# A change to a kernel

A Trainium2 kernel in Tile for eight cores. Each change is traced through the code before it is run; then its result is given, and at the end why.

## The inputs

From the reference program:

~~~python
D_MODEL = 1024
BATCH = 1
SEQ = 512
DEPTH = 2
N_EVEN = (DEPTH + 1) // 2
N_ODD = DEPTH // 2
A_HEADS = 8
A_HEAD_DIM = 64
IDX_HEADS = 4
IDX_DIM = 64
TOPK_MAX = 256
Q_BLOCK = 128
B_HEADS = 4
B_DK = 64
B_DV = 128
GLA_RANK = 16
GLA_TAU = 16.0
GLA_CHUNK = 64
C_WIDTH = D_MODEL
CONV_WIDTH = 31
REL_BUCKETS = 32
REL_MAX_EXACT = 16
REL_MAX_DIST = 128
EPS = 1e-6
A_W = A_HEADS * A_HEAD_DIM
B_KW = B_HEADS * B_DK
B_VW = B_HEADS * B_DV
EVEN_SPLIT = [A_W, A_W, A_W, A_W,
              IDX_HEADS * IDX_DIM, IDX_DIM, IDX_HEADS,
              B_KW, B_KW, B_VW, B_VW, GLA_RANK]
EVEN_COLS = int(sum(EVEN_SPLIT))
ODD_SPLIT = [C_WIDTH, C_WIDTH, C_WIDTH]
ODD_COLS = int(sum(ODD_SPLIT))
MIX_W = A_W + B_VW
kernel_name = "hybrid_dsa_gla_conformer_block"
_drawn_inputs = setup_float32
def setup_float32(seed: int = 0) -> dict:
    key = jax.random.key(0)
    ks = jax.random.split(key, 20)
    f32 = jnp.float32
    nrm = lambda k, shape, s: jax.random.normal(k, shape, f32) * s
    return {
        "x": nrm(ks[0], (BATCH, SEQ, D_MODEL), 1.0),
        "rel_bias": nrm(ks[1], (REL_BUCKETS, A_HEADS), 0.5),
        "norm_even": 1.0 + nrm(ks[2], (N_EVEN, D_MODEL), 0.02),
        "w_in_even": nrm(ks[3], (N_EVEN, D_MODEL, EVEN_COLS), D_MODEL ** -0.5),
        "w_gla_lr": nrm(ks[4], (N_EVEN, GLA_RANK, B_KW), GLA_RANK ** -0.5),
        "b_gla_lr": nrm(ks[5], (N_EVEN, B_KW), 0.1),
        "gla_norm": 1.0 + nrm(ks[6], (N_EVEN, B_DV), 0.02),
        "w_out_even": nrm(ks[7], (N_EVEN, MIX_W, D_MODEL), MIX_W ** -0.5),
        "norm_odd": 1.0 + nrm(ks[8], (N_ODD, D_MODEL), 0.02),
        "w_in_odd": nrm(ks[9], (N_ODD, D_MODEL, ODD_COLS), D_MODEL ** -0.5),
        "conv_w": nrm(ks[10], (N_ODD, CONV_WIDTH, C_WIDTH), CONV_WIDTH ** -0.5),
        "conv_b": nrm(ks[11], (N_ODD, C_WIDTH), 0.02),
        "conv_ln_g": 1.0 + nrm(ks[12], (N_ODD, C_WIDTH), 0.02),
        "conv_ln_b": nrm(ks[13], (N_ODD, C_WIDTH), 0.02),
        "w_out_odd": nrm(ks[14], (N_ODD, C_WIDTH, D_MODEL), C_WIDTH ** -0.5),
        "norm_f": 1.0 + nrm(ks[15], (D_MODEL,), 0.02),
    }
def setup_float32(seed=0):
    import zlib
    import numpy as np
    out = dict(_drawn_inputs(seed))
    spreads = {}
    factors = {'norm_even': 2.949,
     'b_gla_lr': 2.97,
     'gla_norm': 6.568,
     'norm_odd': 6.336,
     'conv_b': 4.409,
     'conv_ln_g': 7.643,
     'conv_ln_b': 8.0,
     'norm_f': 2.864}
    for name, (base, spread) in spreads.items():
        noise = np.random.default_rng([zlib.crc32(name.encode()), seed]).standard_normal(out[name].shape)
        drawn = base * np.exp(spread * noise) if base else spread * noise
        out[name] = __import__('jax').numpy.asarray(drawn.astype(out[name].dtype))
    for name, factor in factors.items():
        out[name] = (out[name] * factor).astype(out[name].dtype)
    return out
def setup_inputs():
    return {k: jnp.asarray(v).astype(jnp.bfloat16) for k, v in setup_float32(0).items()}
~~~

## The kernel

This version passes the check below.

~~~python
import math
from contextlib import ExitStack
import numpy as np
import ml_dtypes
from concourse import mybir
import concourse.bass as bass
BF = mybir.dt.bfloat16
F32 = mybir.dt.float32
I16 = mybir.dt.int16
AF = mybir.ActivationFunctionType
OP = mybir.AluOpType
AX = mybir.AxisListType
ALL = ("core_a", "core_b", "hbm")
GRP = [list(range(8))]
EPS = 1e-6
NEG = -30000.0
def input_shard_spec():
    return {
        "x": (None, ALL, None),
        "conv_w": (None, None, ALL),
        "conv_b": (None, ALL),
    }
def _bucket(d):
    if d < 16:
        return d
    v = np.float32(np.log(np.float32(d) / np.float32(16))) / np.float32(math.log(8.0)) * np.float32(16)
    return min(16 + int(np.float32(v)), 31)
def _consts():
    cb = np.zeros((128, 343), np.float32)
    for j in range(2):
        cb[64 * j : 64 * j + 64, 0:64] = np.arange(64)[:, None] <= np.arange(64)[None, :]
    for hp in range(4):
        for j in range(2):
            for b in range(16):
                cb[32 * hp + 16 * j + b, 167 + 64 * j + 63 - b] = 1.0
    le = lambda t: -(np.arange(64)[:, None] <= np.asarray(t)[None, :]).astype(np.float32)
    t = np.arange(64)
    mid = np.array([15, 47])
    cb[:64, 64:128] = le(t) - le(mid[t // 32])
    cb[:64, 128:130] = le(mid)
    cb[:64, 130:132] = le([63, 63]) - le(mid)
    cb[:64, 132:134] = le([47, 47]) - le(mid)
    cb[:64, 134:135] = le([63])
    cb[:, 135:167] = np.tile(np.eye(32), (4, 1))
    oh = np.zeros((33, 1024), np.float32)
    for u in range(1024):
        d = 511 - u
        oh[32 if d < 0 else _bucket(d), u] = 1.0
    tab = np.zeros((8, 16), np.float32)
    for c in range(8):
        tab[c, :8] = np.arange(8) < c
        tab[c, 8] = 64 * c
        tab[c, 9] = 64 * c - 320
    b16 = lambda a: a.astype(ml_dtypes.bfloat16)
    return b16(cb), b16(oh), tab
def kernel(tc, ins, outs):
    nc = tc.nc
    V, S, G, T = nc.vector, nc.scalar, nc.gpsimd, nc.tensor
    out = outs[0]
    cb_np, oh_np, tab_np = _consts()
    cb_d = nc.inline_tensor(cb_np, name="kc_bf")
    oh_d = nc.inline_tensor(oh_np, name="kc_oh")
    tab_d = nc.inline_tensor(tab_np, name="kc_tab")
    rdram = nc.dram_tensor("relbias_tab", [8, 1024], BF)
    ET = mybir.EngineType
    def gated(inst, dep):
        tc.add_manual_dep(inst.ins, dep.name, mybir.DependencyInfo(mybir.DependencyClass.Sync, mybir.DependencyReason.DATA), reason="queue order")
    with tc.sbuf_pool(name="sb", bufs=1) as P, tc.sbuf_pool(name="sw", bufs=4) as PW, tc.psum_pool(name="psl", bufs=4) as PL, tc.psum_pool(
        name="psa", bufs=4
    ) as PA, tc.manual_schedule(engines={ET.PE, ET.SP, ET.Activation, ET.DVE, ET.Pool}), ExitStack() as es:
        TAGS = {"junk0": "jk", "junk1": "jk", "junk2": "jk"}
        for a, b in (
            ("xg", "thg"),
            ("xh", "tht"),
            ("rl0", "dc"),
            ("rl1", "dg_"),
            ("bias", "nn"),
            ("cp", "sc"),
            ("oh", "x1"),
            ("rsb", "pay"),
            ("xl", "hn1"),
            ("wgb", "vc"),
            ("az", "ln"),
            ("ez", "thl"),
            ("lz", "sl_"),
            ("nz", "xf"),
        ):
            TAGS[a] = TAGS[b] = "sh_" + a
        def st(shape, dt, name):
            if name in ("wk", "wv", "wq", "wqk", "wvb", "wga"):
                return PW.tile(shape, dt, name=name, tag="w8")
            return P.tile(shape, dt, name=name, tag=TAGS.get(name, name))
        def ps(shape, name, dt=F32):
            return PA.tile(shape, dt, name=name, tag="ps")
        def psl(shape, name, dt=F32):
            return PL.tile(shape, dt, name=name, tag="psl")
        kiA = st([64, 8, 64], F32, "kiA")
        kTA = st([128, 8, 256], BF, "kTA")
        vA = st([128, 4, 512], BF, "vA")
        kvA = st([128, 8, 260], BF, "kvA")
        h1x = [st([128, 8, 128], BF, f"h1{j}") for j in range(4)]
        rA = st([128, 8, 64], F32, "rA")
        rec = st([128, 8, 64], BF, "rec")
        recg = st([128, 8, 64], BF, "recg")
        y0 = st([128, 8, 256], BF, "y0")
        y1 = st([128, 8, 256], BF, "y1")
        RX = dict(kiA=kiA, kTA=kTA, vA=vA, kvA=kvA, rA=rA, rec=rec, recg=recg, y0=y0, y1=y1)
        RX.update({f"h1{j}": t for j, t in enumerate(h1x)})
        cc = es.enter_context(tc.collective(replica_groups=GRP, shared_outs=[t[:] for t in RX.values()], sems=len(RX)))
        SEM = dict(zip(RX, cc.sems))
        mhalf = st([128, 1], F32, "mhalf")
        V.memset(mhalf[:], -0.5)
        epsc = st([128, 1], F32, "epsc")
        V.memset(epsc[:], EPS)
        S.preload_act_table_set("natural_log_exp_and_others")
        x2 = st([128, 512], BF, "x2")
        nc.sync.dma_start(out=x2[0:64, :], in_=ins["x"][0, :, 0:512])
        S.dma_start(out=x2[64:128, :], in_=ins["x"][0, :, 512:1024])
        vecg = st([8, 128], BF, "vecg")
        S.dma_start(out=vecg[:], in_=ins["norm_even"][0].rearrange("(k p) -> k p", p=128))
        we = ins["w_in_even"][0].rearrange("(k p) n -> p k n", p=128)
        wkw = st([128, 8, 68], BF, "wkw")
        nc.sync.dma_start(out=wkw[:], in_=we[:, :, 2304:2372])
        wqi = st([128, 8, 256], BF, "wqi")
        nc.sync.dma_start(out=wqi[:], in_=we[:, :, 2048:2304])
        cb = st([128, 343], BF, "cb")
        S.dma_start(out=cb[:], in_=cb_d[:, :])
        wglr = st([17, 256], BF, "wglr")
        S.dma_start(out=wglr[0:16, :], in_=ins["w_gla_lr"][0])
        S.dma_start(out=wglr[16:17, :], in_=ins["b_gla_lr"][0:1, :])
        dif = st([128, 256], F32, "dif")
        G.iota(dif[:], [[1, 256]], base=0, channel_multiplier=-1, allow_small_or_imprecise_dtypes=True)
        tb = st([128, 256], F32, "tb")
        for u in range(2):
            sl = slice(64 * u, 64 * u + 64)
            G.iota(tb[sl, :], [[1, 256]], base=1 + 256 * u, channel_multiplier=0, allow_small_or_imprecise_dtypes=True)
        G.tensor_scalar(tb[:], tb[:], -(2.0 ** -110), None, OP.mult)
        idt = st([128, 128], BF, "idt")
        wz = st([128, 512], BF, "wz")
        V.memset(wz[:], 0.0)
        V.tensor_scalar(idt[:], dif[:, 0:128], 0.0, None, OP.is_equal)
        ident = idt[:]
        id32 = st([128, 128], F32, "id32")
        V.tensor_scalar(id32[:], dif[:, 0:128], 0.0, None, OP.is_equal)
        pairm = st([128, 2, 64], F32, "pairm")
        V.tensor_tensor(
            pairm[:], id32[:, 0:64].unsqueeze(1).to_broadcast([128, 2, 64]), id32[:, 64:128].unsqueeze(1).to_broadcast([128, 2, 64]), OP.add
        )
        ones32 = st([64, 128], F32, "ones32")
        V.memset(ones32[:], 1.0)
        def spin(n, name):
            p_ = ps([128, 512], "spin" + name)
            for i in range(n):
                T.matmul(p_[:], lhsT=wz[:, 0:128], rhs=wz[:], start=True, stop=True)
        spin(6, "0")
        pid = nc.sync.partition_id()
        tab = st([128, 16], F32, "tab")
        nc.sync.dma_start(out=tab[:], in_=tab_d[bass.ds(pid, 1), :].to_broadcast([128, 16]))
        relb = st([33, 8], BF, "relb")
        V.memset(relb[32:33, :], NEG)
        G.dma_start(out=relb[0:32, :], in_=ins["rel_bias"][:, :])
        oh = st([33, 1024], BF, "oh")
        G.dma_start(out=oh[:], in_=oh_d[:, :])
        i2 = st([128, 2, 2, 64], BF, "i2")
        i2l = i2[:, 0].rearrange("p a c -> p (a c)")
        i2u = i2[:, 1].rearrange("p a c -> p (a c)")
        tri = cb[:, 0:64]
        rev = cb[:, 167:343]
        cum = cb[0:64, 64:135]
        ones_k = st([128, 128], BF, "ones_k")
        V.memset(ones_k[:], 1.0 / 1024.0)
        def rms_scale(ss, name):
            pt = ps([128, 1], name + "_ps")
            T.matmul(pt[:], lhsT=pairm[:].rearrange("p a t -> p (a t)"), rhs=ss[:], start=True, stop=True)
            ms = st([128, 1], F32, name + "_ms")
            V.tensor_scalar(ms[:], pt[:], 1.0 / 1024.0, EPS, OP.mult, OP.add)
            r = st([128, 1], F32, name + "_r")
            G.tensor_tensor(r[:], ms[:], mhalf[:], OP.pow)
            return r
        def col_bcast(col, n, name):
            d = st([n, n], F32, name + "_d")
            V.tensor_scalar(d[:], id32[0:n, 0:n], col, None, OP.mult)
            pt = ps([128, n], name + "_p")
            T.matmul(pt[:], lhsT=ones32[0:n, :], rhs=d[:], start=True, stop=True)
            return pt
        def gcol(v, base):
            return v[:, base : base + 8].rearrange("p (nh j) -> p j nh", nh=2).unsqueeze(3).to_broadcast([128, 4, 2, 64])
        junk0 = st([128, 512], BF, "junk0")
        ss0 = st([128, 1], F32, "ss0")
        S.activation(junk0[:], x2[:], AF.Square, accum_out=ss0[:])
        pt0 = ps([128, 4, 128], "pt0", BF)
        for j in range(4):
            T.transpose(pt0[:, j, :], x2[:, 128 * j : 128 * j + 128], ident)
        spin(1, "z")
        pv = ps([128, 8], "pv", BF)
        T.transpose(pv[:], vecg[:], ident[0:8, 0:8])
        vg = st([128, 8], F32, "vg")
        V.tensor_copy(vg[:], pv[:])
        xg = st([128, 4, 2, 64], F32, "xg")
        V.tensor_tensor(xg[:], pt0[:].rearrange("p j (nh t) -> p j nh t", nh=2), gcol(vg, 0), OP.mult)
        r0 = rms_scale(ss0, "r0")
        spin(3, "a")
        xh = st([128, 4, 2, 64], BF, "xh")
        S.copy(xh[:], xg[:])
        xl = st([128, 4, 2, 64], BF, "xl")
        V.tensor_tensor(xl[:], xg[:], xh[:], OP.subtract)
        pr0 = col_bcast(r0[0:64, :], 64, "r0b")
        rbc = st([128, 64], F32, "rbc")
        S.copy(rbc[:], pr0[:])
        def hk(k):
            return hT[:, k % 4, k // 4, :]
        def proj_T(dst_ps, w, c0, m):
            for k in range(8):
                T.matmul(dst_ps, lhsT=w[:, k, c0 : c0 + m], rhs=hk(k), start=(k == 0), stop=(k == 7))
        def xparts():
            for a, xt in enumerate((xh, xl)):
                for k in range(8):
                    yield a * 8 + k, k, xt[:, k % 4, k // 4, :]
        pki = ps([64, 64], "pki")
        for i, k, xk in xparts():
            T.matmul(pki[:], lhsT=wkw[:, k, 0:64], rhs=xk, start=(i == 0), stop=(i == 15))
        kiT = st([64, 64], F32, "kiT")
        t_ki = V.tensor_tensor(kiT[:], pki[:], rbc[0:64, :], OP.mult).ins
        cc.remote_dma_broadcast_einops(kiA[:], kiT[:], remote_sem=SEM["kiA"], repeat="R p f -> S p R f")
        cc.wait_inc(SEM["kiA"], 16, acquire=[kiA[:]])
        hT = st([128, 4, 2, 64], BF, "hT")
        G.tensor_tensor(
            hT[:].rearrange("p j n t -> p (j n) t"), xg[:].rearrange("p j n t -> p (j n) t"), rbc[:].unsqueeze(1).to_broadcast([128, 8, 64]), OP.mult
        )
        cp = st([128, 256], F32, "cp")
        for u in range(2):
            sl = slice(64 * u, 64 * u + 64)
            V.tensor_scalar(cp[sl, :], dif[sl, :], tab[sl, 8 + u : 9 + u], -1.0e30, OP.is_gt, OP.mult)
        V.tensor_tensor(cp[:], cp[:], tb[:], OP.add)
        pqi = ps([64, 4, 64], "pqi")
        for h in range(4):
            for i, k, xk in xparts():
                T.matmul(pqi[:, h, :], lhsT=wqi[:, k, 64 * h : 64 * h + 64], rhs=xk, start=(i == 0), stop=(i == 15))
        qiT = st([64, 4, 64], F32, "qiT")
        S.copy(qiT[:], pqi[:])
        pw = ps([128, 4], "pw")
        for j in range(2):
            for i, k, xk in xparts():
                T.matmul(pw[64 * j : 64 * j + 64, :], lhsT=xk, rhs=wkw[:, k, 64:68], start=(i == 0), stop=(i == 15))
        wcol = st([128, 4], F32, "wcol")
        V.tensor_copy(wcol[:], pw[:])
        wd = st([128, 2, 64], F32, "wd")
        for pr in range(2):
            for j in range(2):
                sl = slice(64 * j, 64 * j + 64)
                V.tensor_scalar(wd[sl, pr, :], ident[sl, 64 * j : 64 * j + 64], wcol[sl, 2 * pr + j : 2 * pr + j + 1], None, OP.mult)
        def wload(name, c0, dep=None):
            w = st([128, 8, 512], BF, name)
            d = nc.sync.dma_start(out=w[:], in_=we[:, :, c0 : c0 + 512])
            if dep is not None:
                gated(d, dep)
            return w
        wgb = st([128, 8, 528], BF, "wgb")
        nc.sync.dma_start(out=wgb[:], in_=we[:, :, 3396:3924])
        wqk = st([128, 8, 512], BF, "wqk")
        nc.sync.dma_start(out=wqk[:, 0:1], in_=we[:, 0:1, 2372:2884])
        gated(nc.sync.dma_start(out=wqk[:, 1:8], in_=we[:, 1:8, 2372:2884]), t_ki)
        wvb = wload("wvb", 2884)
        wk = wload("wk", 512)
        kif = kiA[:].rearrange("p r t -> p (r t)")
        cum32 = st([64, 71], F32, "cum32")
        G.tensor_copy(cum32[:], cum)
        G.memset(i2[:], 0.0)
        for j in range(2):
            sl = slice(64 * j, 64 * j + 64)
            G.tensor_copy(i2[sl, j], ident[sl, sl].unsqueeze(1).to_broadcast([64, 2, 64]))
        lrT = st([17, 64], BF, "lrT")
        G.memset(lrT[:], 1.0)
        sf = [st([128, 2, 16], F32, f"sf{i}") for i in range(4)]
        for t in sf:
            G.memset(t[:], 0.0)
        plr = ps([16, 64], "plr")
        proj_T(plr[:], wgb, 512, 16)
        S.copy(lrT[0:16, :], plr[:])
        pz = ps([64, 256], "pz")
        rl, psc = [], []
        for pr in range(2):
            pc_ = ps([128, 512], f"psc{pr}")
            T.matmul(pc_[:], lhsT=qiT[:, 2 * pr : 2 * pr + 2, :].rearrange("p h t -> p (h t)"), rhs=kif, start=True, stop=True)
            r = st([128, 512], F32, f"rl{pr}")
            if pr == 0:
                S.activation(r[:], pc_[:], AF.Relu)
            else:
                V.tensor_scalar(r[:], pc_[:], 0.0, None, OP.max)
            rl.append(r)
        T.matmul(pz[:], lhsT=lrT[:], rhs=wglr[:], start=True, stop=True)
        pscore = ps([128, 256], "pscore")
        for pr in range(2):
            for u in range(2):
                T.matmul(
                    pscore[64 * u : 64 * u + 64, :],
                    lhsT=wd[:, pr, :],
                    rhs=rl[pr][:, 256 * u : 256 * u + 256],
                    start=(pr == 0),
                    stop=(pr == 1),
                    skip_group_check=True,
                )
            if pr == 0:
                T.matmul(pscore[:], lhsT=id32[:], rhs=cp[:], start=False, stop=False, skip_group_check=True)
        vec = st([57, 128], BF, "vec")
        G.dma_start(out=vec[0:8, :], in_=ins["norm_odd"][0].rearrange("(k p) -> k p", p=128))
        G.dma_start(out=vec[8:16, :], in_=ins["conv_ln_g"][0].rearrange("(k p) -> k p", p=128))
        G.dma_start(out=vec[16:24, :], in_=ins["conv_ln_b"][0].rearrange("(k p) -> k p", p=128))
        G.dma_start(out=vec[24:25, :], in_=ins["gla_norm"][0:1, :])
        G.dma_start(out=vec[25:26, :], in_=ins["conv_b"][0:1, :])
        G.dma_start(out=vec[26:57, :], in_=ins["conv_w"][0])
        az = st([64, 256], F32, "az")
        S.activation(az[:], pz[:], AF.Abs)
        ez = st([64, 256], F32, "ez")
        S.activation(ez[:], az[:], AF.Exp, scale=-1.0)
        nz = st([64, 256], F32, "nz")
        S.activation(nz[:], pz[:], AF.Relu, scale=-1.0)
        lz = st([64, 256], F32, "lz")
        S.activation(lz[:], ez[:], AF.Ln, bias=1.0)
        work = st([128, 256], F32, "work")
        sc = st([128, 256], F32, "sc")
        srt = st([128, 16, 8], F32, "srt")
        for b in range(16):
            srct = pscore if b == 0 else work
            V.max(srt[:, b, :], srct[:])
            if b < 15:
                V.match_replace(out=work[:], in_to_replace=srt[:, b, :], in_values=srct[:], imm_value=-3.0e38)
            if b == 0:
                S.copy(sc[:], pscore[:])
        srf = srt[:].rearrange("p b e -> p (b e)")
        swp = st([128, 128], F32, "swp")
        V.tensor_copy(swp[0:64, :], srf[64:128, ::-1])
        V.tensor_copy(swp[64:128, :], srf[0:64, ::-1])
        top = st([128, 128], F32, "top")
        V.tensor_tensor(top[:], srf, swp[:], OP.max)
        thr = st([128, 1], F32, "thr")
        V.tensor_reduce(thr[:], top[:], AX.X, OP.min)
        pen = st([128, 256], BF, "pen")
        V.tensor_scalar(pen[:], sc[:], thr[:], NEG, OP.is_lt, OP.mult)
        rsb = st([8, 1024], BF, "rsb")
        for n2 in range(2):
            pr8 = ps([8, 512], f"pr8{n2}")
            T.matmul(pr8[:], lhsT=relb[:], rhs=oh[:, 512 * n2 : 512 * n2 + 512], start=True, stop=True)
            S.copy(rsb[:, 512 * n2 : 512 * n2 + 512], pr8[:])
        wq = wload("wq", 0)
        nc.sync.dma_start(out=rdram[:, :], in_=rsb[:])
        wv = wload("wv", 1024)
        bias = st([128, 560], BF, "bias")
        nc.sync.dma_start(out=bias[:], in_=bass.AP(rdram, pid * (-64) + 448, [[1024, 8], [1, 16], [1, 560]]))
        pbc = ps([128, 2, 71], "pbc")
        for hp in range(2):
            for z, zt in enumerate((nz, lz)):
                T.matmul(pbc[:, hp, :], lhsT=zt[:, 128 * hp : 128 * hp + 128], rhs=cum32[:], start=(z == 0), stop=(z == 1))
        dm = st([128, 2, 64], F32, "dm")
        S.copy(dm[:], pbc[:, :, 0:64])
        dmk = st([128, 2, 64], F32, "dmk")
        G.tensor_scalar(dmk[:], dm[:], -640.0, None, OP.max)
        dmq = st([128, 2, 64], F32, "dmq")
        fex = st([128, 3, 2, 2], F32, "fex")
        S.activation(fex[:].rearrange("p i a s -> p a i s"), pbc[:, :, 64:70].rearrange("p a (i s) -> p a i s", i=3), AF.Exp, scale=1.0 / 16)
        bl = st([128, 2], F32, "bl")
        S.copy(bl[:], pbc[:, :, 70])
        pqk = ps([128, 4, 64], "pqk")
        for i in (2, 3, 0, 1):
            proj_T(pqk[:, i, :], wqk, 128 * i, 128)
        qkb = st([128, 4, 64], F32, "qkb")
        S.copy(qkb[:, 2:4], pqk[:, 2:4])
        e2 = st([128, 2, 2, 32], F32, "e2")
        fl = lambda t: t[:].rearrange("p a s t -> p (a s t)")
        S.activation(fl(e2), dmk[:].rearrange("p a t -> p (a t)"), AF.Exp, scale=-1.0 / 16)
        S.mul(qkb[:, 0:2], pqk[:, 0:2], 0.125)
        pvb = ps([128, 512], "pvb")
        for k in range(8):
            for j in range(2):
                T.matmul(pvb[64 * j : 64 * j + 64, :], lhsT=hk(k), rhs=wvb[:, k, :], start=(k == 0), stop=(k == 7))
        vb = st([128, 512], BF, "vb")
        S.copy(vb[:], pvb[:])
        q1 = st([128, 2, 2, 32], BF, "q1")
        k1 = st([128, 2, 2, 32], BF, "k1")
        G.tensor_tensor(fl(k1), qkb[:, 2:4].rearrange("p a t -> p (a t)"), fl(e2), OP.mult)
        q2 = st([128, 2, 2, 32], BF, "q2")
        k2 = st([128, 2, 2, 32], BF, "k2")
        kB = st([128, 2, 2, 32], BF, "kB")
        def fbc(i):
            return fex[:, i].unsqueeze(3).to_broadcast([128, 2, 2, 32])
        G.tensor_tensor(k2[:], k1[:], fbc(1), OP.mult)
        pgb = ps([128, 256], "pgb")
        for k in range(8):
            for hp in range(2):
                T.matmul(pgb[64 * hp : 64 * hp + 64, :], lhsT=hk(k), rhs=wgb[:, k, 256 * hp : 256 * hp + 256], start=(k == 0), stop=(k == 7))
        pkt = ps([64, 2, 128], "pkt", BF)
        for hp in range(2):
            T.transpose(pkt[:, hp, :], k2[:, hp].rearrange("p s t -> p (s t)"), ident)
        kk = st([64, 2, 128], BF, "kk")
        S.copy(kk[:], pkt[:])
        pkv = ps([128, 2, 128], "pkv")
        for hp in range(2):
            for j in range(2):
                h = 2 * hp + j
                T.matmul(pkv[64 * j : 64 * j + 64, hp, :], lhsT=kk[:, hp, 64 * j : 64 * j + 64], rhs=vb[0:64, 128 * h : 128 * h + 128], start=True, stop=True)
        kvs = st([128, 260], BF, "kvs")
        G.tensor_copy(kvs[:, 256:258], bl[:])
        G.tensor_tensor(kvs[:, 258:260], bl[:], kvs[:, 256:258], OP.subtract)
        G.tensor_scalar(dmq[:], dm[:], 640.0, None, OP.min)
        t_kv = S.copy(kvs[:, 0:256], pkv[:].rearrange("p a e -> p (a e)")).ins
        cc.remote_dma_broadcast_einops(kvA[:], kvs[:], remote_sem=SEM["kvA"], repeat="R p f -> S p R f")
        cc.wait_inc(SEM["kvA"], 16, acquire=[kvA[:]])
        e1 = st([128, 2, 2, 32], F32, "e1")
        S.activation(fl(e1), dmq[:].rearrange("p a t -> p (a t)"), AF.Exp, scale=1.0 / 16)
        S.preload_act_table_set("exp_and_others")
        pk = ps([128, 4, 64], "pk")
        for hp in range(4):
            proj_T(pk[:, hp, :], wk, 128 * hp, 128)
        kT = st([128, 4, 64], BF, "kT")
        t_k = S.copy(kT[:], pk[:]).ins
        cc.remote_dma_broadcast_einops(kTA[:], kT[:].rearrange("p h t -> p (h t)"), remote_sem=SEM["kTA"], repeat="R p f -> S p R f")
        cc.wait_inc(SEM["kTA"], 16, acquire=[kTA[:]])
        pvt = ps([128, 57], "pvt", BF)
        T.transpose(pvt[:], vec[:], ident[0:57, 0:57])
        vt = st([128, 57], F32, "vt")
        S.copy(vt[:], pvt[:])
        gn2 = st([128, 1], F32, "gn2")
        G.tensor_scalar(gn2[:], vt[:, 24:25], 0.5, None, OP.mult)
        wga = wload("wga", 1536, t_k)
        woe = st([128, 8, 1024], BF, "woe")
        def load_woe(kq):
            return nc.sync.dma_start(
                out=woe[:, 2 * kq : 2 * kq + 2], in_=ins["w_out_even"][0, 256 * kq : 256 * kq + 256].rearrange("(k p) n -> p k n", p=128)
            )
        load_woe(2)
        load_woe(3)
        G.tensor_tensor(fl(q1), qkb[:, 0:2].rearrange("p a t -> p (a t)"), fl(e1), OP.mult)
        G.tensor_tensor(kB[:], k1[:], fbc(2), OP.mult)
        G.tensor_tensor(q2[:], q1[:], fbc(0), OP.mult)
        thb = st([128, 256], F32, "thb")
        S.activation(thb[:], pgb[:], AF.Tanh, scale=0.5)
        gbs = st([128, 256], F32, "gbs")
        S.copy(gbs[:], pgb[:])
        gb1 = st([128, 256], F32, "gb1")
        S.activation(gb1[:], thb[:], AF.Identity, bias=1.0)
        spin(2, "k")
        pq = ps([128, 4, 64], "pq")
        for hp in range(4):
            proj_T(pq[:, hp, :], wq, 128 * hp, 128)
        qT = st([128, 4, 64], BF, "qT")
        S.mul(qT[:], pq[:], 0.125)
        lg = [psl([128, 512], f"lg{hp}") for hp in range(4)]
        for a in range(4):
            for hp in range(4):
                sl = slice(32 * hp, 32 * hp + 32)
                T.matmul(
                    lg[hp][:], lhsT=rev[sl, 16 * a : 16 * a + 128], rhs=bias[sl, 16 * a : 16 * a + 512], start=(a == 0), stop=False, skip_group_check=True
                )
        pat = ps([128, 2, 64], "pat")
        for hp in range(2):
            for j in range(2):
                sl = slice(64 * j, 64 * j + 64)
                T.matmul(pat[sl, hp, 0:32], lhsT=k1[sl, hp].rearrange("p s t -> p (s t)"), rhs=q1[sl, hp, 0, :], start=True, stop=True)
                T.matmul(pat[sl, hp, 32:64], lhsT=kB[sl, hp].rearrange("p s t -> p (s t)"), rhs=q1[sl, hp, 1, :], start=True, stop=True)
        at = st([128, 2, 64], BF, "at")
        at0 = st([128, 2, 64], BF, "at0")
        S.copy(at0[:], pat[:])
        G.tensor_tensor(at[:], at0[:], tri.unsqueeze(1).to_broadcast([128, 2, 64]), OP.mult)
        mskb = tab[:, 0:8].unsqueeze(1).to_broadcast([128, 2, 8])
        bla = st([128, 2, 8], F32, "bla")
        kvt = kvA[:, :, 256:260].rearrange("p m (i a) -> p i a m", i=2)
        G.tensor_tensor(bla[:], kvt[:, 0], kvt[:, 1], OP.add)
        G.tensor_tensor(sf[0][:, :, 0:7], bla[:, :, 1:8], mskb[:, :, 1:8], OP.mult)
        for i, d in enumerate((1, 2, 4)):
            G.tensor_tensor(sf[i + 1][:, :, 0:8], sf[i][:, :, 0:8], sf[i][:, :, d : d + 8], OP.add)
        wex = st([128, 2, 8], F32, "wex")
        S.activation(wex[:], sf[3][:, :, 0:8], AF.Exp, scale=1.0 / 16)
        wm = st([128, 8, 2], F32, "wm")
        G.tensor_tensor(wm[:].rearrange("p m a -> p a m"), wex[:], mskb, OP.mult)
        qw = st([128, 8, 2, 64], BF, "qw")
        G.tensor_tensor(
            qw[:],
            q2[:].rearrange("p a s t -> p a (s t)").unsqueeze(1).to_broadcast([128, 8, 2, 64]),
            wm[:].unsqueeze(3).to_broadcast([128, 8, 2, 64]),
            OP.mult,
        )
        wc2 = st([128, 31], F32, "wc2")
        dgw = st([128, 31, 32], BF, "dgw")
        upad = st([128, 30 + 512], BF, "upad")
        gb2 = st([128, 256], F32, "gb2")
        G.tensor_tensor(gb2[:], gb1[:], gbs[:], OP.mult)
        for hp in range(4):
            for j in range(2):
                sl = slice(64 * j, 64 * j + 64)
                T.matmul(
                    lg[hp][sl, :],
                    lhsT=qT[sl, hp, :],
                    rhs=kTA[sl, :, 64 * hp : 64 * hp + 64],
                    start=False,
                    stop=False,
                    skip_group_check=True,
                )
        for hp in range(4):
            T.matmul(lg[hp][:, 0:256], lhsT=i2l, rhs=pen[:], start=False, stop=False, skip_group_check=True)
            T.matmul(lg[hp][:, 256:512], lhsT=i2u, rhs=pen[:], start=False, stop=True, skip_group_check=True)
        sm = st([128, 4], F32, "sm")
        p, mxs = [], []
        for hp in range(4):
            mx = st([128, 1], F32, f"mx{hp}")
            V.tensor_reduce(mx[:], lg[hp][:], AX.X, OP.max, negate=True)
            mxs.append(mx)
            p.append(st([128, 4, 8, 16], BF, f"p{hp}"))
        def att_exp(hp):
            S.activation(p[hp][:], lg[hp][:].rearrange("p (r q s) -> p q r s", r=8, q=4), AF.Exp, bias=mxs[hp][:], accum_out=sm[:, hp : hp + 1])
        att_exp(0)
        att_exp(1)
        pvv = ps([128, 256], "pvv")
        for k in range(8):
            for nh in range(2):
                T.matmul(pvv[64 * nh : 64 * nh + 64, :], lhsT=hk(k), rhs=wv[:, k, 256 * nh : 256 * nh + 256], start=(k == 0), stop=(k == 7))
        vo = st([64, 512], BF, "vo")
        S.copy(vo[:, 0:256], pvv[0:64, :])
        t_v = S.copy(vo[:, 256:512], pvv[64:128, :]).ins
        cc.remote_dma_broadcast_einops(vA[:], vo[:], remote_sem=SEM["vA"], repeat="R (q p) f -> S (R p) q f", sizes={"q": 4, "p": 16})
        cc.wait_inc(SEM["vA"], 16, acquire=[vA[:]])
        pobs = [ps([128, 128], f"pob{j}") for j in range(2)]
        for m in range(-1, 8):
            for h in range(4):
                hp, j = h // 2, h % 2
                sl = slice(64 * j, 64 * j + 64)
                po_ = pobs[j][64 * hp : 64 * hp + 64, :]
                if m < 0:
                    T.matmul(po_, lhsT=at[sl, hp, :], rhs=vb[sl, 128 * h : 128 * h + 128], start=True, stop=False)
                else:
                    T.matmul(po_, lhsT=qw[sl, m, hp, :], rhs=kvA[sl, m, 128 * hp : 128 * hp + 128], start=False, stop=(m == 7))
        sso = st([128, 2], F32, "sso")
        jo = st([128, 128], BF, "jo")
        for j in range(2):
            S.activation(jo[:], pobs[j][:], AF.Square, accum_out=sso[:, j : j + 1])
        mso = st([128, 2], F32, "mso")
        G.tensor_scalar(mso[:], sso[:], 1.0 / 128.0, EPS, OP.mult, OP.add)
        rso = st([128, 2], F32, "rso")
        G.tensor_tensor(rso[:], mso[:], mhalf[:].to_broadcast([128, 2]), OP.pow)
        mix = st([128, 8, 64], BF, "mix")
        att_exp(2)
        att_exp(3)
        G.memset(upad[:, 0:30], 0.0)
        G.tensor_scalar(wc2[:], vt[:, 26:57], 0.5, None, OP.mult)
        G.tensor_tensor(
            dgw[:], cb[:, 135:167].unsqueeze(1).to_broadcast([128, 31, 32]), wc2[:].unsqueeze(2).to_broadcast([128, 31, 32]), OP.mult
        )
        for kq in (0, 1):
            gated(load_woe(kq), t_v)
        wodd = st([128, 3, 8, 128], BF, "wodd")
        wo_src = ins["w_in_odd"][0].rearrange("(k p) n -> p k n", p=128)
        def load_wodd(g3, kk):
            return nc.sync.dma_start(out=wodd[:, g3, kk], in_=wo_src[:, kk, bass.ds(pid * 128 + g3 * 1024, 128)])
        load_wodd(1, slice(0, 8))
        load_wodd(0, slice(0, 8))
        pga = ps([128, 4, 64], "pga")
        for hp in range(4):
            proj_T(pga[:, hp, :], wga, 128 * hp, 128)
        tha = st([128, 4, 64], F32, "tha")
        S.activation(tha[:], pga[:], AF.Tanh, scale=0.5)
        pT = st([128, 4, 4, 128], BF, "pT")
        poa = ps([128, 4, 64], "poa")
        ptp, drs = [], []
        ob = st([128, 256], BF, "ob")
        for hp in range(4):
            if hp == 3:
                for j in range(2):
                    jc = slice(128 * j, 128 * j + 128)
                    V.scalar_tensor_tensor(ob[:, jc], pobs[j][:], rso[:, j : j + 1], gb2[:, jc], OP.mult, OP.mult)
            rs = st([128, 1], F32, f"rs{hp}")
            V.reciprocal(rs[:], sm[:, hp : hp + 1])
            dr = st([128, 128], BF, f"dr{hp}")
            V.tensor_scalar(dr[:], ident, rs[:], None, OP.mult)
            drs.append(dr)
        spin(3, "m")
        for hp in range(4):
            pt_ = psl([128, 4, 128], f"ptp{hp}")
            for q in range(4):
                T.matmul(pt_[:, q, :], lhsT=p[hp][:, q].rearrange("p r s -> p (r s)"), rhs=drs[hp][:], start=True, stop=True)
            (V.tensor_copy if hp == 2 else S.copy)(pT[:, hp], pt_[:])
            if hp == 2:
                pmb = ps([128, 2, 128], "pmb", BF)
                for j in range(2):
                    T.transpose(pmb[:, j, :], ob[:, 128 * j : 128 * j + 128], ident)
                V.tensor_scalar(
                    mix[:, 4:8, :].rearrange("p (a j) t -> p j a t", a=2), pmb[:].rearrange("p j (a t) -> p j a t", a=2), gn2[:], None, OP.mult
                )
        sga = st([128, 4, 64], F32, "sga")
        V.scalar_tensor_tensor(
            sga[:].rearrange("p h t -> p (h t)"), tha[:].rearrange("p h t -> p (h t)"), 1.0, pga[:].rearrange("p h t -> p (h t)"), OP.add, OP.mult
        )
        px1 = [ps([128, 256], "px1a"), psl([128, 256], "px1b")]
        def out0(ks, halves=(0, 1)):
            for k in ks:
                for a in halves:
                    for nh in range(2):
                        c0 = 512 * nh + 256 * a
                        T.matmul(
                            px1[a][64 * nh : 64 * nh + 64, :], lhsT=mix[:, k, :], rhs=woe[:, k, c0 : c0 + 256], start=(k == 4), stop=(k == 3)
                        )
        for hp in range(4):
            if hp == 3:
                out0((4, 5))
            for j in range(2):
                h = 2 * hp + j
                for q in range(4):
                    T.matmul(
                        poa[64 * j : 64 * j + 64, hp, :],
                        lhsT=vA[:, q, 64 * h : 64 * h + 64],
                        rhs=pT[:, hp, q, 64 * j : 64 * j + 64],
                        start=(q == 0),
                        stop=(q == 3),
                    )
        V.scalar_tensor_tensor(mix[:, 0:4, :], poa[:], 0.5, sga[:], OP.mult, OP.mult)
        out0((6, 7))
        out0(range(0, 2))
        out0(range(2, 4), (0,))
        out0(range(2, 4), (1,))
        S.preload_act_table_set("natural_log_exp_and_others")
        def rms_ln(ss, name):
            pt = ps([128, 1], name + "_ps")
            for a in range(2):
                T.matmul(pt[:], lhsT=pairm[:].rearrange("p a t -> p (a t)"), rhs=ss[:, a : a + 1], start=(a == 0), stop=(a == 1))
            l = st([128, 1], F32, name + "_l")
            S.activation(l[:], pt[:], AF.Ln, scale=1.0 / 1024.0, bias=epsc[:])
            r = st([128, 1], F32, name + "_r")
            S.activation(r[:], l[:], AF.Exp, scale=-0.5)
            return r
        x1 = st([128, 512], F32, "x1")
        hn1 = st([128, 512], BF, "hn1")
        ss1 = st([128, 2], F32, "ss1")
        junk1 = st([128, 512], BF, "junk1")
        hs = [slice(0, 256), slice(256, 512)]
        pt1 = ps([128, 4, 128], "pt1", BF)
        h1 = st([128, 4, 2, 64], BF, "h1")
        for a in range(2):
            V.tensor_tensor(hn1[:, hs[a]], px1[a][:], x2[:, hs[a]], OP.add)
            for j in (2 * a, 2 * a + 1):
                T.transpose(pt1[:, j, :], hn1[:, 128 * j : 128 * j + 128], ident)
            S.activation(junk1[:, hs[a]], hn1[:, hs[a]], AF.Square, accum_out=ss1[:, a : a + 1])
        for j in range(4):
            t_h1 = V.tensor_tensor(
                h1[:, j],
                pt1[:, j].rearrange("p (nh t) -> p nh t", nh=2),
                vt[:, 0:8].rearrange("p (nh j) -> p j nh", nh=2)[:, j].unsqueeze(2).to_broadcast([128, 2, 64]),
                OP.mult,
            ).ins
            cc.remote_dma_broadcast_einops(
                h1x[j][:], h1[:, j].rearrange("p n t -> p (n t)"), remote_sem=SEM[f"h1{j}"], repeat="R p f -> S p R f"
            )
        gated(load_wodd(2, slice(0, 4)), t_h1)
        spin(2, "2")
        r1 = rms_ln(ss1, "r1")
        spin(4, "2b")
        S.preload_act_table_set("exp_and_others")
        pr1 = col_bcast(r1[0:64, :], 64, "r1b")
        rb1 = st([128, 64], F32, "rb1")
        t_rb = V.tensor_copy(rb1[:], pr1[:]).ins
        for a in range(2):
            V.tensor_tensor(x1[:, hs[a]], px1[a][:], x2[:, hs[a]], OP.add)
        cc.remote_dma_broadcast_einops(rA[:], rb1[:], remote_sem=SEM["rA"], repeat="R p f -> S p R f")
        cc.wait_inc(SEM["rA"], 16, acquire=[rA[:]])
        for j in range(4):
            cc.wait_inc(SEM[f"h1{j}"], 16, acquire=[h1x[j][:]])
        gated(load_wodd(2, slice(4, 8)), t_rb)
        woo = st([128, 8, 1024], BF, "woo")
        d = nc.sync.dma_start(out=woo[:], in_=ins["w_out_odd"][0].rearrange("(k p) n -> p k n", p=128))
        gated(d, t_rb)
        nf = st([128, 512], BF, "nf")
        for nh in range(2):
            nc.sync.dma_start(
                out=nf[64 * nh : 64 * nh + 64, :],
                in_=ins["norm_f"][nh * 512 : nh * 512 + 512].unsqueeze(0).to_broadcast([64, 512]),
            )
        pp = [psl([128, 512], f"pp{g3}") for g3 in range(3)]
        def pp_mm(g3, j, nh, start, stop):
            T.matmul(
                pp[g3][:], lhsT=wodd[:, g3, 4 * nh + j, :], rhs=h1x[j][:, :, 64 * nh : 64 * nh + 64], start=start, stop=stop
            )
        for g3, j in ((1, 0), (0, 0), (1, 1), (0, 1), (1, 2), (1, 3), (0, 2), (0, 3)):
            for nh in range(2):
                pp_mm(g3, j, nh, j == 0 and nh == 0, j == 3 and nh == 1)
        for j in range(4):
            pp_mm(2, j, 0, j == 0, False)
        pp_mm(2, 0, 1, False, False)
        thg = st([128, 512], F32, "thg")
        tht = st([128, 512], F32, "tht")
        pay = st([128, 8, 64], BF, "pay")
        payg = st([128, 8, 64], BF, "payg")
        rf = rA[:].rearrange("p r t -> p (r t)")
        pr_ = st([128, 512], F32, "pr_")
        for a in range(2):
            V.tensor_tensor(pr_[:, hs[a]], pp[1][:, hs[a]], rf[:, hs[a]], OP.mult)
            S.activation(thg[:, hs[a]], pr_[:, hs[a]], AF.Tanh, scale=0.5)
        for a in range(2):
            V.scalar_tensor_tensor(thg[:, hs[a]], thg[:, hs[a]], 1.0, rf[:, hs[a]], OP.add, OP.mult)
        for a in range(2):
            V.tensor_tensor(upad[:, 30 + 256 * a : 286 + 256 * a], thg[:, hs[a]], pp[0][:, hs[a]], OP.mult)
        pc = [ps([128, 512], f"pc{g}") for g in range(4)]
        vc = st([128, 4, 512], BF, "vc")
        for i in range(31):
            for g in range(4):
                j = i % 4
                T.matmul(
                    pc[g][32 * j : 32 * j + 32, :],
                    lhsT=dgw[32 * g : 32 * g + 32, i, :],
                    rhs=upad[32 * g : 32 * g + 32, i : i + 512],
                    start=(i < 4),
                    stop=(i + 4 > 30),
                    skip_group_check=True,
                )
        pp_mm(2, 1, 1, False, False)
        pp_mm(2, 2, 1, False, False)
        py = [psl([128, 256], f"py{a}") for a in range(2)]
        for a in range(2):
            for g in range(4):
                (V.tensor_copy if g % 2 else S.copy)(vc[:, g, hs[a]], pc[g][:, hs[a]])
            if a == 1:
                pp_mm(2, 3, 1, False, True)
            for g in range(4):
                T.matmul(py[a][32 * g : 32 * g + 32, :], lhsT=cb[:, 135:167], rhs=vc[:, g, hs[a]], start=True, stop=True, skip_group_check=True)
        S.activation(pay[:, 0:4, :], py[0][:].rearrange("p (r t) -> p r t", r=4), AF.Identity, bias=vt[:, 25:26])
        pg_ = st([128, 512], F32, "pg_")
        V.tensor_tensor(pg_[:, hs[0]], pp[2][:, hs[0]], rf[:, hs[0]], OP.mult)
        py1 = py[1][:].rearrange("p (r t) -> p r t", r=4)
        V.tensor_scalar(pay[:, 4:6, :], py1[:, 0:2], vt[:, 25:26], None, OP.add)
        S.activation(pay[:, 6:8, :], py1[:, 2:4], AF.Identity, bias=vt[:, 25:26])
        cc.remote_dma_broadcast_einops(rec[:], pay[:], remote_sem=SEM["rec"], rearrange="R p S f -> S p R f")
        V.tensor_tensor(pg_[:, hs[1]], pp[2][:, hs[1]], rf[:, hs[1]], OP.mult)
        for a in range(2):
            S.activation(tht[:, hs[a]], pg_[:, hs[a]], AF.Tanh, scale=0.5)
        S.preload_act_table_set("natural_log_exp_and_others")
        cc.wait_inc(SEM["rec"], 16, acquire=[rec[:]])
        spin(7, "3")
        pmu = ps([128, 64], "pmu")
        for k in range(8):
            T.matmul(pmu[:], lhsT=ones_k[:], rhs=rec[:, k, :], start=(k == 0), stop=(k == 7))
        spin(4, "4")
        ks = [slice(0, 4), slice(4, 8)]
        def bch(t):
            return t.unsqueeze(1).to_broadcast([128, 4, 64])
        def bcc(c0, a):
            return vt[:, c0 + 4 * a : c0 + 4 * a + 4].unsqueeze(2).to_broadcast([128, 4, 64])
        dc = st([128, 8, 64], F32, "dc")
        dsq = st([128, 8, 64], BF, "dsq")
        pva = ps([128, 64], "pva")
        for a in range(2):
            V.tensor_tensor(dc[:, ks[a]], rec[:, ks[a], :], bch(pmu[:]), OP.subtract)
            S.activation(dsq[:, ks[a]], dc[:, ks[a]], AF.Square)
        V.scalar_tensor_tensor(
            payg[:], tht[:].rearrange("p (r t) -> p r t", r=8), 1.0, pg_[:].rearrange("p (r t) -> p r t", r=8), OP.add, OP.mult
        )
        cc.remote_dma_broadcast_einops(recg[:], payg[:], remote_sem=SEM["recg"], rearrange="R p S f -> S p R f")
        for k in range(8):
            T.matmul(pva[:], lhsT=ones_k[:], rhs=dsq[:, k, :], start=(k == 0), stop=(k == 7))
        lv = st([128, 64], F32, "lv")
        S.activation(lv[:], pva[:], AF.Ln, bias=epsc[:])
        rv = st([128, 64], F32, "rv")
        S.activation(rv[:], lv[:], AF.Exp, scale=-0.5)
        S.preload_act_table_set("exp_and_others")
        spin(7, "5")
        dg_ = st([128, 8, 64], F32, "dg_")
        nn = st([128, 8, 64], F32, "nn")
        ln = st([128, 8, 64], F32, "ln")
        thl = st([128, 8, 64], F32, "thl")
        sl_ = st([128, 8, 64], F32, "sl_")
        f = st([128, 8, 64], BF, "f")
        for a in range(2):
            V.tensor_tensor(dg_[:, ks[a]], dc[:, ks[a]], bcc(8, a), OP.mult)
        pcs = [slice(0, 2), slice(2, 5), slice(5, 8)]
        def pb(t, kk):
            return t.unsqueeze(1).to_broadcast([128, kk.stop - kk.start, 64])
        def ln_piece(kk):
            V.tensor_tensor(nn[:, kk], dg_[:, kk], pb(rv[:], kk), OP.mult)
            V.tensor_tensor(ln[:, kk], nn[:, kk], vt[:, 16 + kk.start : 16 + kk.stop].unsqueeze(2).to_broadcast([128, kk.stop - kk.start, 64]), OP.add)
            S.activation(thl[:, kk], ln[:, kk], AF.Tanh, scale=0.5)
            G.tensor_tensor(sl_[:, kk], ln[:, kk], recg[:, kk, :], OP.mult)
        def f_piece(kk):
            V.scalar_tensor_tensor(f[:, kk], thl[:, kk], 1.0, sl_[:, kk], OP.add, OP.mult)
        cc.wait_inc(SEM["recg"], 16, acquire=[recg[:]])
        ln_piece(pcs[0])
        ln_piece(pcs[1])
        f_piece(pcs[0])
        ln_piece(pcs[2])
        f_piece(pcs[1])
        f_piece(pcs[2])
        S.preload_act_table_set("natural_log_exp_and_others")
        px2 = [ps([128, 256], f"px2{a}") for a in range(2)]
        for ks_, halves in ((range(0, 5), (0, 1)), (range(5, 8), (0,)), (range(5, 8), (1,))):
            for k in ks_:
                for a in halves:
                    for nh in range(2):
                        c0 = 512 * nh + 256 * a
                        T.matmul(px2[a][64 * nh : 64 * nh + 64, :], lhsT=f[:, k, :], rhs=woo[:, k, c0 : c0 + 256], start=(k == 0), stop=(k == 7))
        xf = st([128, 512], F32, "xf")
        ss2 = st([128, 2], F32, "ss2")
        junk2 = st([128, 512], BF, "junk2")
        for a in range(2):
            V.scalar_tensor_tensor(xf[:, hs[a]], px2[a][:], 0.25, x1[:, hs[a]], OP.mult, OP.add)
            S.activation(junk2[:, hs[a]], xf[:, hs[a]], AF.Square, accum_out=ss2[:, a : a + 1])
        xn = st([128, 512], F32, "xn")
        for a in range(2):
            V.tensor_tensor(xn[:, hs[a]], xf[:, hs[a]], nf[:, hs[a]], OP.mult)
        r2 = rms_ln(ss2, "r2")
        yo = st([128, 512], BF, "yo")
        for yr, sem, c0, c1, d0, eng in ((y0, "y0", 0, 128, 0, V), (y0, "y0", 128, 256, 128, V), (y1, "y1", 256, 512, 0, S)):
            if eng is V:
                V.tensor_scalar(yo[:, c0:c1], xn[:, c0:c1], r2[:], None, OP.mult)
            else:
                S.mul(yo[:, c0:c1], xn[:, c0:c1], r2[:])
            cc.remote_dma_broadcast_einops(
                yr[:, :, d0 : d0 + c1 - c0], yo[:, c0:c1], remote_sem=SEM[sem], repeat="R p f -> S p R f"
            )
        ov = out[0].rearrange("(r t) (n a c) -> n a t r c", r=8, n=2, a=2)
        for a, yr in enumerate((y0, y1)):
            cc.wait_inc(SEM[f"y{a}"], 32 if a == 0 else 16, acquire=[yr[:]])
        for a, yr in enumerate((y0, y1)):
            for nh in range(2):
                (nc.sync if nh == 0 else S).dma_start(out=ov[nh, a], in_=yr[64 * nh : 64 * nh + 64])
~~~

## The check

Each version is built for the chip and then run in the instruction-level simulator with its race detector on. The run must end, and the outputs must be finite and agree with the reference within bounds. A version can fail by a data race, a semaphore race, a deadlock, NaN or inf, wrong values, a read of memory that it has not written, or a refusal by the build. The simulator fills memory that was never written with NaN and refuses most reads of bytes that still belong to an earlier tile. Tile gives a tile its slot at its first write; tiles of one tag take their slots in the order in which the code first writes them, while other ready work may be reordered; a deadlock over slots is found when the kernel is built.

## Change 1, to the kernel above

~~~diff
--- before.py
+++ after.py
@@ -423,12 +423,13 @@
         G.tensor_scalar(gn2[:], vt[:, 24:25], 0.5, None, OP.mult)
         wga = wload("wga", 1536, t_k)
         woe = st([128, 8, 1024], BF, "woe")
-        def load_woe(kq):
+        def load_woe(k0, k1):
             return nc.sync.dma_start(
-                out=woe[:, 2 * kq : 2 * kq + 2], in_=ins["w_out_even"][0, 256 * kq : 256 * kq + 256].rearrange("(k p) n -> p k n", p=128)
+                out=woe[:, k0:k1], in_=ins["w_out_even"][0, 128 * k0 : 128 * k1].rearrange("(k p) n -> p k n", p=128)
             )
-        load_woe(2)
-        load_woe(3)
+        load_woe(4, 6)
+        load_woe(6, 8)
+        load_woe(0, 1)
         G.tensor_tensor(fl(q1), qkb[:, 0:2].rearrange("p a t -> p (a t)"), fl(e1), OP.mult)
         G.tensor_tensor(kB[:], k1[:], fbc(2), OP.mult)
         G.tensor_tensor(q2[:], q1[:], fbc(0), OP.mult)
@@ -544,8 +545,8 @@
         G.tensor_tensor(
             dgw[:], cb[:, 135:167].unsqueeze(1).to_broadcast([128, 31, 32]), wc2[:].unsqueeze(2).to_broadcast([128, 31, 32]), OP.mult
         )
-        for kq in (0, 1):
-            gated(load_woe(kq), t_v)
+        for kq in (1, 2, 3):
+            gated(load_woe(kq, kq + 1), t_v)
         wodd = st([128, 3, 8, 128], BF, "wodd")
         wo_src = ins["w_in_odd"][0].rearrange("(k p) n -> p k n", p=128)
         def load_wodd(g3, kk):
@@ -613,8 +614,8 @@
         V.scalar_tensor_tensor(mix[:, 0:4, :], poa[:], 0.5, sga[:], OP.mult, OP.mult)
         out0((6, 7))
         out0(range(0, 2))
-        out0(range(2, 4), (0,))
-        out0(range(2, 4), (1,))
+        out0((2,))
+        out0((3,))
         S.preload_act_table_set("natural_log_exp_and_others")
         def rms_ln(ss, name):
             pt = ps([128, 1], name + "_ps")
@@ -630,27 +631,26 @@
         ss1 = st([128, 2], F32, "ss1")
         junk1 = st([128, 512], BF, "junk1")
         hs = [slice(0, 256), slice(256, 512)]
-        pt1 = ps([128, 4, 128], "pt1", BF)
+        pt1 = [ps([128, 2, 128], "pt1a", BF), psl([128, 2, 128], "pt1b", BF)]
         h1 = st([128, 4, 2, 64], BF, "h1")
         for a in range(2):
             V.tensor_tensor(hn1[:, hs[a]], px1[a][:], x2[:, hs[a]], OP.add)
             for j in (2 * a, 2 * a + 1):
-                T.transpose(pt1[:, j, :], hn1[:, 128 * j : 128 * j + 128], ident)
+                T.transpose(pt1[a][:, j % 2, :], hn1[:, 128 * j : 128 * j + 128], ident)
             S.activation(junk1[:, hs[a]], hn1[:, hs[a]], AF.Square, accum_out=ss1[:, a : a + 1])
         for j in range(4):
             t_h1 = V.tensor_tensor(
                 h1[:, j],
-                pt1[:, j].rearrange("p (nh t) -> p nh t", nh=2),
+                pt1[j // 2][:, j % 2].rearrange("p (nh t) -> p nh t", nh=2),
                 vt[:, 0:8].rearrange("p (nh j) -> p j nh", nh=2)[:, j].unsqueeze(2).to_broadcast([128, 2, 64]),
                 OP.mult,
             ).ins
             cc.remote_dma_broadcast_einops(
                 h1x[j][:], h1[:, j].rearrange("p n t -> p (n t)"), remote_sem=SEM[f"h1{j}"], repeat="R p f -> S p R f"
             )
-        gated(load_wodd(2, slice(0, 4)), t_h1)
         spin(2, "2")
         r1 = rms_ln(ss1, "r1")
-        spin(4, "2b")
+        spin(3, "2b")
         S.preload_act_table_set("exp_and_others")
         pr1 = col_bcast(r1[0:64, :], 64, "r1b")
         rb1 = st([128, 64], F32, "rb1")
@@ -661,6 +661,7 @@
         cc.wait_inc(SEM["rA"], 16, acquire=[rA[:]])
         for j in range(4):
             cc.wait_inc(SEM[f"h1{j}"], 16, acquire=[h1x[j][:]])
+        gated(load_wodd(2, slice(0, 4)), t_rb)
         gated(load_wodd(2, slice(4, 8)), t_rb)
         woo = st([128, 8, 1024], BF, "woo")
         d = nc.sync.dma_start(out=woo[:], in_=ins["w_out_odd"][0].rearrange("(k p) n -> p k n", p=128))
@@ -676,12 +677,11 @@
             T.matmul(
                 pp[g3][:], lhsT=wodd[:, g3, 4 * nh + j, :], rhs=h1x[j][:, :, 64 * nh : 64 * nh + 64], start=start, stop=stop
             )
-        for g3, j in ((1, 0), (0, 0), (1, 1), (0, 1), (1, 2), (1, 3), (0, 2), (0, 3)):
+        for g3, j in ((1, 0), (0, 0), (1, 1), (1, 2), (1, 3), (0, 1), (0, 2), (0, 3)):
             for nh in range(2):
                 pp_mm(g3, j, nh, j == 0 and nh == 0, j == 3 and nh == 1)
         for j in range(4):
             pp_mm(2, j, 0, j == 0, False)
-        pp_mm(2, 0, 1, False, False)
         thg = st([128, 512], F32, "thg")
         tht = st([128, 512], F32, "tht")
         pay = st([128, 8, 64], BF, "pay")
@@ -708,22 +708,21 @@
                     stop=(i + 4 > 30),
                     skip_group_check=True,
                 )
+        pp_mm(2, 0, 1, False, False)
         pp_mm(2, 1, 1, False, False)
-        pp_mm(2, 2, 1, False, False)
         py = [psl([128, 256], f"py{a}") for a in range(2)]
         for a in range(2):
             for g in range(4):
                 (V.tensor_copy if g % 2 else S.copy)(vc[:, g, hs[a]], pc[g][:, hs[a]])
             if a == 1:
+                pp_mm(2, 2, 1, False, False)
                 pp_mm(2, 3, 1, False, True)
             for g in range(4):
                 T.matmul(py[a][32 * g : 32 * g + 32, :], lhsT=cb[:, 135:167], rhs=vc[:, g, hs[a]], start=True, stop=True, skip_group_check=True)
         S.activation(pay[:, 0:4, :], py[0][:].rearrange("p (r t) -> p r t", r=4), AF.Identity, bias=vt[:, 25:26])
         pg_ = st([128, 512], F32, "pg_")
         V.tensor_tensor(pg_[:, hs[0]], pp[2][:, hs[0]], rf[:, hs[0]], OP.mult)
-        py1 = py[1][:].rearrange("p (r t) -> p r t", r=4)
-        V.tensor_scalar(pay[:, 4:6, :], py1[:, 0:2], vt[:, 25:26], None, OP.add)
-        S.activation(pay[:, 6:8, :], py1[:, 2:4], AF.Identity, bias=vt[:, 25:26])
+        V.tensor_scalar(pay[:, 4:8, :], py[1][:].rearrange("p (r t) -> p r t", r=4), vt[:, 25:26], None, OP.add)
         cc.remote_dma_broadcast_einops(rec[:], pay[:], remote_sem=SEM["rec"], rearrange="R p S f -> S p R f")
         V.tensor_tensor(pg_[:, hs[1]], pp[2][:, hs[1]], rf[:, hs[1]], OP.mult)
         for a in range(2):
@@ -769,18 +768,18 @@
         pcs = [slice(0, 2), slice(2, 5), slice(5, 8)]
         def pb(t, kk):
             return t.unsqueeze(1).to_broadcast([128, kk.stop - kk.start, 64])
-        def ln_piece(kk):
+        for kk in pcs:
             V.tensor_tensor(nn[:, kk], dg_[:, kk], pb(rv[:], kk), OP.mult)
+        cc.wait_inc(SEM["recg"], 16, acquire=[recg[:]])
+        for i, kk in enumerate(pcs):
             V.tensor_tensor(ln[:, kk], nn[:, kk], vt[:, 16 + kk.start : 16 + kk.stop].unsqueeze(2).to_broadcast([128, kk.stop - kk.start, 64]), OP.add)
             S.activation(thl[:, kk], ln[:, kk], AF.Tanh, scale=0.5)
-            G.tensor_tensor(sl_[:, kk], ln[:, kk], recg[:, kk, :], OP.mult)
+            if i < 2:
+                G.tensor_tensor(sl_[:, kk], ln[:, kk], recg[:, kk, :], OP.mult)
         def f_piece(kk):
             V.scalar_tensor_tensor(f[:, kk], thl[:, kk], 1.0, sl_[:, kk], OP.add, OP.mult)
-        cc.wait_inc(SEM["recg"], 16, acquire=[recg[:]])
-        ln_piece(pcs[0])
-        ln_piece(pcs[1])
         f_piece(pcs[0])
-        ln_piece(pcs[2])
+        V.tensor_tensor(sl_[:, pcs[2]], ln[:, pcs[2]], recg[:, pcs[2], :], OP.mult)
         f_piece(pcs[1])
         f_piece(pcs[2])
         S.preload_act_table_set("natural_log_exp_and_others")
~~~

### Trace

1. Hunks in order.
   - `load_woe(k0, k1)`: loads `woe` by row blocks, 4-6, 6-8 and 0-1 ungated after `wga`.
   - Rows 1, 2, 3 become three loads gated on `t_v`.
   - `out0((2,))`, `out0((3,))` replace the two half-wise calls; they touch `px1`.
   - `pt1` becomes two BF tiles, one of tag "ps" and one of tag "psl"; `load_wodd(2, slice(0, 4))` leaves its place after `t_h1`; `spin` "2b" drops to 3.
   - That load returns, gated on `t_rb`.
   - The `pp` loop is reordered and `pp_mm(2, 0, 1)` leaves its place before the gating work.
   - `pp_mm(2, 0, 1)` lands after the convolution, `pp_mm(2, 2, 1)` moves into the `a == 1` branch, and `pay[:, 4:8]` is written by one VectorE op.
   - Layer norm: all `nn` pieces precede the `recg` wait; `sl_` of the last piece moves from GpSimd to VectorE.

2. Is all of `woe` written, from the right rows? The old call kq covered rows `256*kq : 256*kq+256` into k = 2kq, 2kq+1. The new one covers `128*k0 : 128*k1` into k0..k1-1. Trips: (4,6) is rows 512-767, two blocks; (6,8) is 768-1023; (0,1) is 0-127, one block, shape [128,1,1024] on both sides; then (1,2), (2,3), (3,4). The union is k = 0..7, each once. `MIX_W` is 1024, so the last row is in range. All six calls precede the first `out0((4, 5))` in the code, so Tile sees write then read. The early (0,1) writes a fresh tile with its own tag, so no earlier reader exists.

3. Does the `out0` order keep the sums? `start=(k == 4)`, `stop=(k == 3)`. The k order is 4,5 | 6,7 | 0,1 | 2 | 3. For each of `px1[0]`, `px1[1]` and each nh the first matmul is k=4 and the last k=3, eight in all. The two nh parts sit on partitions 0-63 and 64-127, hence different quadrants; the Trainium skill's PSUM page states that what a first matmul clears is the bank on the quadrants it writes, so the nh=1 start leaves the nh=0 bits alone. The default `halves=(0, 1)` includes both tiles.

4. `pt1a`, `pt1b`: each is 2 x 128 x 2 bytes = 512 bytes per partition, inside one bank. For j = 0, 1: a=0, slots 0, 1 of `pt1[0]`; j = 2, 3: a=1, slots 0, 1 of `pt1[1]`. The reads use `pt1[j // 2][:, j % 2]`: j=0 → (0,0), j=1 → (0,1), j=2 → (1,0), j=3 → (1,1). These match the writes. Each transpose is a unit-step run of 128 two-byte elements at byte 0 or 256, so the aligned-pair rule for 2-byte transposes is met. The [128,128] view splits into nh=2, t=64 as before.

5. Question: can the extra "psl" tile starve four slots? First writes in order: `lg0..3`, `ptp0..3`, `px1b`, `pt1b`, `pp1`, `pp0`, `pp2`, `py0`, `py1`.
   - By the time of `px1b` and `pt1b` the `ptp` tiles are drained by their copies into `pT`, two slots remaining free.
   - `pp1` and `pp0` take those two.
   - `pp2` then needs the slot of `pt1b` (last read by the `h1` op of j=3) or of `px1b` (last read by `V.tensor_tensor(x1[:, hs[a]], px1[a][:], ...)`, a=1). Both reads are written before any `pp` matmul, and depend on PE work already issued: the transposes and `col_bcast`. No cycle.
   - `py0` takes the other of those slots.
   - `py1` needs one more: `pp1` is last read by the `pr_` ops and `pp0` by the `upad` ops, both ahead of the convolution that itself reads `upad`.
   
   `pp2` stays live until the second `pg_`, holding one slot; with `py0` and `py1` that makes three, so the count closes.

6. "ps" tag: the number and order of tiles is unchanged: `px1a`, `pt1a`, spin "2", `r1_ps`, spin "2b", `r1b_p`, `pc0..3`. With `px1a` held until the `x1` add, spin "2b" uses the slot of `pt1a` or of spin "2". `pt1a` is now read by j=0, 1 only, so it frees no later. The `pc` tiles need all four, which are free once `x1` and `rb1` are done; both come before.

7. `wodd` g3=2: slice 0-4 and 4-8 are still both loaded, now both gated on `t_rb`, a VectorE copy whose inputs do not depend on these loads. The readers `pp_mm(2, ...)` come later in the code. What went with the removed place was only the edge on `t_h1`; `t_rb` follows it on VectorE.

8. `pp` loop by hand: g3=1 runs j=0, 1, 2, 3; g3=0 runs j=0, then 1, 2, 3. Start is at j=0, nh=0 and stop at j=3, nh=1, both last in their bank. For `pp2`: (0..3, nh=0) with start on j=0; then (0,1) and (1,1) after the convolution; then (2,1) and (3,1, stop) at `a == 1`. Eight terms, each once. Both `pg_` reads of `pp[2]` come after the stop. While `pp2` is open its bank belongs to no other tile, so no start in `pc` or `py` clears its bits.

9. `pay[:, 4:8]`: input `py[1]` [128,256] viewed r=4, t=64; output [128,4,64] BF in SBUF. It reads one PSUM tensor plus a [P,1] fp32 scalar, legal for VectorE. ScalarE writes 0:4, so 0:8 is complete before the `rec` broadcast. The tag is shared with `rsb`, whose readers finished long before.

10. Layer norm. `nn` pieces 0-2, 2-5, 5-8 read `dg_` and `rv`, neither tied to `recg`. The wait still stands before the first `recg` read. Pieces i=0, 1 of `sl_` go to GpSimd. Is `sl_[5:8]` written before its read? `V.tensor_tensor(sl_[:, pcs[2]], ln[:, pcs[2]], recg[:, pcs[2], :], OP.mult)` precedes `f_piece(pcs[2])`, after `ln` of 5:8. Operands are all SBUF starting at partition 0, fp32 and bf16 inputs; `rec` was read by VectorE the same way after its own acquire. VectorE and GpSimd write disjoint columns of `sl_`, and Tile sets the semaphores. The slot of `lz` (tag shared with `sl_`) was released after the `pbc` matmuls. The loop name `kk` hides the older tile `kk`, whose last use was `pkv`; `pb` takes its own parameter.

11. Same values reach every sum. The one changed rounding path, `pay[:, 6:8]` on VectorE instead of ScalarE, is an fp32 add cast to bf16 either way. The riskiest new access is `pt1b` taking a "psl" slot; the `x1` adds and the `h1` reads, both before the `pp` matmuls, close it. No fault was found, so the version should pass.

Verdict before the run: it passes the check (chance of passing: 90 in 100).

### Result

The version passed the check.

## Why change 1 passed

A near version failed with a data race:

~~~text
concourse.bass_interp.WorkerRaceCondition: Worker process crashed during simulation: 1 (exit code 1), 2 (exit code 1), 3 (exit code 1), 5 (exit code 1), 6 (exit code 1), 7 (exit code 1), 8 (exit code 1)
Worker 1 raised bass_rust.RaceCondition: Multi-core race on recg_118: prior op issued by core 0, current op issued by core 0 (detected on core 0)
READ(recg_118) without proper synchronization with prior op WRITE(recg_118) that updates collective_6_88 to 2, but this READ only waited on collective_6_88 >= 0.
[cut]
~~~

From that version to this one:

~~~diff
--- before.py
+++ after.py
@@ -771,4 +771,5 @@
         for kk in pcs:
             V.tensor_tensor(nn[:, kk], dg_[:, kk], pb(rv[:], kk), OP.mult)
+        cc.wait_inc(SEM["recg"], 16, acquire=[recg[:]])
         for i, kk in enumerate(pcs):
             V.tensor_tensor(ln[:, kk], nn[:, kk], vt[:, 16 + kk.start : 16 + kk.stop].unsqueeze(2).to_broadcast([128, kk.stop - kk.start, 64]), OP.add)
~~~

The place most easily broken is the read of `recg` in the new layer-norm loop. The change dissolves `ln_piece` and sets `cc.wait_inc(SEM["recg"], 16, acquire=[recg[:]])` between the `nn` loop, which does not touch `recg`, and the loop whose `G.tensor_tensor(sl_[:, kk], ln[:, kk], recg[:, kk, :], OP.mult)` reads it first. The VectorE product for `pcs[2]` follows as well.

The rule, from the tools' settled facts: the call executes nothing by default, and later accesses to the buffers under `acquire=` wait for the count. The `recg` push uses `rearrange=`, so each of 8 senders adds 2: 8 x 2 = 16, the declared count.

The near version differs by exactly that line. Its message says a READ of `recg_118` "only waited on collective_6_88 >= 0", against a WRITE that brings that semaphore to 2. With no declaration, no reader got a wait, so the eight senders' writes and the products were unordered. The pair printed is issued by one core (core 0 for both), so the WRITE shown is that core's own share of the broadcast; the peers' writes lack the wait in the same way. The message does not name the reading instruction; likely it is the first `sl_` product. In the kernel before the change the same call stood before `ln_piece(pcs[0])`.

On a chip. No chip run of this version is shown, and a pass in the simulator leaves that open.

The trace in hindsight. Step 10 decided it: "The wait still stands before the first `recg` read" is the line whose absence raced. Step 11 ranks `pt1b` as the riskiest access instead, though the near run points to `recg`.

Step 8: "both last in their bank" is wrong for the start, which is the first matmul of its bank; only the stop is last. Step 11: "The one changed rounding path" is wrong: `sl_[:, pcs[2]]` also changes engine, GpSimd to VectorE, so there are two. Neither alters the verdict.

The pass settles the slot doubts of steps 5 and 6 for the build, and the values for the simulator.

To carry over. When a helper holding reads of a remotely written buffer is split or moved, check that its `cc.wait_inc` with that buffer under `acquire=` still stands before the first read and carries the full count.
